# A change to a kernel

A Trainium2 kernel in raw Bass for eight cores. Each change is traced through the code before it is run; then its result is given, and at the end why.

## The reference

~~~python
import jax, jax.numpy as jnp
from jax import lax
import numpy as np
D_MODEL = 1024
BATCH = 16
SEQ = 2048
DEPTH = 2
N_A_LAYERS = DEPTH // 2
N_B_LAYERS = DEPTH - N_A_LAYERS
CHUNK = 64
EPS = 1e-6
NEG_INF = -1e30
HEADS_A = 16
HEAD_DIM_A = D_MODEL // HEADS_A
LEFT_CHUNKS = 8
BAND = (LEFT_CHUNKS + 1) * CHUNK
MAX_REL = 128
HEADS_B = D_MODEL // 128
NOPE_DIM = 128
ROPE_DIM = 64
V_DIM = 128
Q_LORA = 768
KV_LORA = 256
ROPE_THETA = 10000.0
Q_BLOCK = 128
D_FF = ((8 * D_MODEL // 3 + 127) // 128) * 128
kernel_name = "yoco_chunked_relpos_mla_macaron"
def rms_norm(x, g):
    xf = x.astype(jnp.float32)
    y = xf * lax.rsqrt(jnp.mean(xf * xf, axis=-1, keepdims=True) + EPS)
    return (y * g.astype(jnp.float32)).astype(x.dtype)
def swiglu(h, w_in, w_out):
    u = h @ w_in
    return (jax.nn.silu(u[..., :D_FF]) * u[..., D_FF:]) @ w_out
def rope_tables(seq_len):
    half = ROPE_DIM // 2
    freqs = ROPE_THETA ** (-jnp.arange(half, dtype=jnp.float32) / half)
    ang = jnp.arange(seq_len, dtype=jnp.float32)[:, None] * freqs[None, :]
    return jnp.cos(ang), jnp.sin(ang)
def apply_rope(x, cos, sin):
    half = ROPE_DIM // 2
    cos = cos.astype(x.dtype)
    sin = sin.astype(x.dtype)
    x1, x2 = x[..., :half], x[..., half:]
    return jnp.concatenate([x1 * cos - x2 * sin, x2 * cos + x1 * sin], axis=-1)
def chunked_relpos_attention(h, w_qkv, w_o, rel_table):
    B, S, _ = h.shape
    nc = S // CHUNK
    qkv = (h @ w_qkv).reshape(B, S, 3, HEADS_A, HEAD_DIM_A)
    q, k, v = qkv[:, :, 0], qkv[:, :, 1], qkv[:, :, 2]
    pad = LEFT_CHUNKS * CHUNK
    kp = jnp.pad(k, ((0, 0), (pad, 0), (0, 0), (0, 0)))
    vp = jnp.pad(v, ((0, 0), (pad, 0), (0, 0), (0, 0)))
    qi = jnp.arange(CHUNK)[:, None]
    kj = jnp.arange(BAND)[None, :]
    rel_idx = jnp.clip(pad + qi - kj, -MAX_REL, MAX_REL) + MAX_REL
    bias = rel_table[:, rel_idx].astype(jnp.float32)
    q_chunks = jnp.moveaxis(q.reshape(B, nc, CHUNK, HEADS_A, HEAD_DIM_A), 1, 0)
    scale = HEAD_DIM_A ** -0.5
    def one_chunk(args):
        qc, c = args
        start = c * CHUNK
        kb = lax.dynamic_slice_in_dim(kp, start, BAND, axis=1)
        vb = lax.dynamic_slice_in_dim(vp, start, BAND, axis=1)
        s = jnp.einsum('bqhd,bkhd->bhqk', qc, kb).astype(jnp.float32) * scale + bias
        valid = kj >= pad - start
        s = jnp.where(valid[None, None], s, NEG_INF)
        p = jax.nn.softmax(s, axis=-1).astype(vb.dtype)
        return jnp.einsum('bhqk,bkhd->bqhd', p, vb)
    out = lax.map(one_chunk, (q_chunks, jnp.arange(nc)))
    out = jnp.moveaxis(out, 0, 1).reshape(B, S, HEADS_A * HEAD_DIM_A)
    return out @ w_o
def mla_shared_kv(h_kv, w_down, latent_norm, w_up, cos, sin):
    B, S, _ = h_kv.shape
    ckr = h_kv @ w_down
    c_kv = rms_norm(ckr[..., :KV_LORA], latent_norm)
    k_rope = apply_rope(ckr[..., KV_LORA:], cos, sin)
    kv = (c_kv @ w_up).reshape(B, S, HEADS_B, NOPE_DIM + V_DIM)
    return kv[..., :NOPE_DIM], k_rope, kv[..., NOPE_DIM:]
def mla_attention(h, w_dq, q_norm, w_uq, w_o, k_nope, k_rope, v, cos, sin):
    B, S, _ = h.shape
    cq = rms_norm(h @ w_dq, q_norm)
    q = (cq @ w_uq).reshape(B, S, HEADS_B, NOPE_DIM + ROPE_DIM)
    q_nope = q[..., :NOPE_DIM]
    q_rope = apply_rope(q[..., NOPE_DIM:], cos[:, None], sin[:, None])
    nb = S // Q_BLOCK
    qn_blocks = jnp.moveaxis(q_nope.reshape(B, nb, Q_BLOCK, HEADS_B, NOPE_DIM), 1, 0)
    qr_blocks = jnp.moveaxis(q_rope.reshape(B, nb, Q_BLOCK, HEADS_B, ROPE_DIM), 1, 0)
    key_chunk = jnp.arange(S) // CHUNK
    scale = (NOPE_DIM + ROPE_DIM) ** -0.5
    def one_block(args):
        qn, qr, bidx = args
        s = (jnp.einsum('bqhd,bkhd->bhqk', qn, k_nope)
             + jnp.einsum('bqhr,bkr->bhqk', qr, k_rope)).astype(jnp.float32) * scale
        q_chunk = (bidx * Q_BLOCK + jnp.arange(Q_BLOCK)) // CHUNK
        mask = key_chunk[None, :] <= q_chunk[:, None]
        s = jnp.where(mask[None, None], s, NEG_INF)
        p = jax.nn.softmax(s, axis=-1).astype(v.dtype)
        return jnp.einsum('bhqk,bkhd->bqhd', p, v)
    out = lax.map(one_block, (qn_blocks, qr_blocks, jnp.arange(nb)))
    out = jnp.moveaxis(out, 0, 1).reshape(B, S, HEADS_B * V_DIM)
    return out @ w_o
def setup_inputs(seed: int = 0) -> dict:
    key = jax.random.key(seed)
    ks = jax.random.split(key, 24)
    def w(k, shape, fan_in):
        return jax.random.normal(k, shape, jnp.float32) * fan_in ** -0.5
    def gain(k, shape):
        return 1.0 + 0.05 * jax.random.normal(k, shape, jnp.float32)
    return {
        "x": jax.random.normal(ks[0], (BATCH, SEQ, D_MODEL), jnp.float32),
        "ffn1_norm": gain(ks[1], (DEPTH, D_MODEL)),
        "ffn1_w_in": w(ks[2], (DEPTH, D_MODEL, 2 * D_FF), D_MODEL),
        "ffn1_w_out": w(ks[3], (DEPTH, D_FF, D_MODEL), D_FF),
        "mix_norm": gain(ks[4], (DEPTH, D_MODEL)),
        "ffn2_norm": gain(ks[5], (DEPTH, D_MODEL)),
        "ffn2_w_in": w(ks[6], (DEPTH, D_MODEL, 2 * D_FF), D_MODEL),
        "ffn2_w_out": w(ks[7], (DEPTH, D_FF, D_MODEL), D_FF),
        "a_w_qkv": w(ks[8], (N_A_LAYERS, D_MODEL, 3 * HEADS_A * HEAD_DIM_A), D_MODEL),
        "a_rel_bias": 0.5 * jax.random.normal(ks[9], (N_A_LAYERS, HEADS_A, 2 * MAX_REL + 1), jnp.float32),
        "a_w_o": w(ks[10], (N_A_LAYERS, HEADS_A * HEAD_DIM_A, D_MODEL), HEADS_A * HEAD_DIM_A),
        "kv_norm": gain(ks[11], (D_MODEL,)),
        "kv_w_down": w(ks[12], (D_MODEL, KV_LORA + ROPE_DIM), D_MODEL),
        "kv_latent_norm": gain(ks[13], (KV_LORA,)),
        "kv_w_up": w(ks[14], (KV_LORA, HEADS_B * (NOPE_DIM + V_DIM)), KV_LORA),
        "b_w_dq": w(ks[15], (N_B_LAYERS, D_MODEL, Q_LORA), D_MODEL),
        "b_q_norm": gain(ks[16], (N_B_LAYERS, Q_LORA)),
        "b_w_uq": w(ks[17], (N_B_LAYERS, Q_LORA, HEADS_B * (NOPE_DIM + ROPE_DIM)), Q_LORA),
        "b_w_o": w(ks[18], (N_B_LAYERS, HEADS_B * V_DIM, D_MODEL), HEADS_B * V_DIM),
        "final_norm": gain(ks[19], (D_MODEL,)),
    }
def reference(x, ffn1_norm, ffn1_w_in, ffn1_w_out, mix_norm, ffn2_norm, ffn2_w_in,
              ffn2_w_out, a_w_qkv, a_rel_bias, a_w_o, kv_norm, kv_w_down,
              kv_latent_norm, kv_w_up, b_w_dq, b_q_norm, b_w_uq, b_w_o, final_norm):
    S = x.shape[1]
    cos, sin = rope_tables(S)
    h = x
    k_nope = k_rope = v_shared = None
    for layer in range(DEPTH):
        h = h + 0.5 * swiglu(rms_norm(h, ffn1_norm[layer]), ffn1_w_in[layer], ffn1_w_out[layer])
        hn = rms_norm(h, mix_norm[layer])
        if layer < N_A_LAYERS:
            h = h + chunked_relpos_attention(hn, a_w_qkv[layer], a_w_o[layer], a_rel_bias[layer])
        else:
            li = layer - N_A_LAYERS
            h = h + mla_attention(hn, b_w_dq[li], b_q_norm[li], b_w_uq[li], b_w_o[li],
                                  k_nope, k_rope, v_shared, cos, sin)
        h = h + 0.5 * swiglu(rms_norm(h, ffn2_norm[layer]), ffn2_w_in[layer], ffn2_w_out[layer])
        if layer == N_A_LAYERS - 1:
            k_nope, k_rope, v_shared = mla_shared_kv(rms_norm(h, kv_norm), kv_w_down,
                                                     kv_latent_norm, kv_w_up, cos, sin)
    return rms_norm(h, final_norm)
~~~

## The kernel

This version passes the check below. Parts that the changes do not touch are left out, as marked.

~~~python
# ... lines 1 to 5 stand in the diff
F32 = mybir.dt.float32
BF16 = mybir.dt.bfloat16
AF = mybir.ActivationFunctionType
ALU = mybir.AluOpType
NCORES = 8
D = 1024
S = 2048
# ... lines 13 to 16 left out
NJ = 22
# ... lines 18 to 23 left out
G_KV = 48
# ... lines 25 to 33 left out
class R:
    __slots__ = ('n', 'lw', 'rd')
    def __init__(self, n=''):
        self.n = n
        self.lw = None
        self.rd = []
class Op:
    __slots__ = ('eng', 'fn', 'deps', 'pos', 'chan', 'cidx', 'inc', 'cnt', 'rdeps')
class Sched:
    def __init__(self):
        self.ops = {e: [] for e in ENGS}
        self.chans = {}
    def add(self, eng, fn, rd=(), wr=(), chan=None):
        op = Op()
        op.eng = eng
        op.fn = fn
# ... lines 50 to 53 left out
        deps = set()
# ... lines 55 to 61 left out
        op.deps = deps
# ... lines 63 to 89 left out
    def emit(self, nc, stack, final_chans):
# ... lines 91 to 98 left out
        for e in ENGS:
# ... lines 100 to 104 left out
            sems[e] = stack.enter_context(nc.semaphore('s_' + e))
        csems = {}
        for ch in self.chans:
            csems[ch] = stack.enter_context(nc.semaphore('c_' + ch))
        ops = self.ops
        chans = self.chans
        def body_for(e):
            def body(eng):
# ... lines 113 to 132 left out
                if e == 'sp':
                    for ch in final_chans:
                        eng.wait_ge(csems[ch], 16 * chans[ch][0])
# ... lines 136 to 142 left out
def _pc(w, c):
    n = w.shape[1]
    return np.ascontiguousarray(w.reshape(c, 128, n).transpose(1, 0, 2)).reshape(128, c * n)
def build_weight_tiles(inp):
    tiles = []
    index = {}
    def put(name, arr):
        index[name] = len(tiles)
        tiles.append(arr)
# ... lines 152 to 160 left out
    for a in range(8):
        qk = np.concatenate([wqkv[:, a * 128:(a + 1) * 128], wqkv[:, 1024 + a * 128:1024 + (a + 1) * 128]], axis=1)
        put(('a', 'qk', a), _pc(qk, 8))
        put(('a', 'v', a), _pc(wqkv[:, 2048 + a * 128:2048 + (a + 1) * 128], 8))
    awo = inp['a_w_o'][0]
    for i in range(8):
        put(('a', 'o', i), _pc(awo[:, i * 128:(i + 1) * 128], 8))
    wd = inp['kv_w_down']
# ... lines 169 to 188 stand in the diff
    blob = np.zeros((len(tiles), 128, WT), np.float32)
    widths = {}
    for name, k in index.items():
        a = tiles[k]
        blob[k, :, :a.shape[1]] = a
        widths[name] = a.shape[1]
    return blob, index, widths
def tile_index():
# ... lines 197 to 199 left out
    def put(name, w):
        nonlocal k
        index[name] = k
        widths[name] = w
        k += 1
    for f in range(4):
        for j in range(NJ):
            put(('f', f, 'in', j), 2048)
        for i in range(8):
            put(('f', f, 'out', i), 2816)
    for a in range(8):
        put(('a', 'qk', a), 2048)
        put(('a', 'v', a), 1024)
# ... lines 213 to 223 stand in the diff
def build_consts(inp):
    def g8(v):
        return v.reshape(-1, 128).T
    gains = np.zeros((128, NG), np.float32)
    gains[:, 0:8] = g8(inp['ffn1_norm'][0])
# ... lines 229 to 237 left out
    tab = inp['a_rel_bias'][0]
# ... lines 239 to 243 left out
    bias = tab[:, idx]
    bias = bias.reshape(8, 2, 128, 2, 128).transpose(0, 2, 1, 3, 4)
    bias = np.ascontiguousarray(bias).reshape(8, 128, 512).astype(np.float32)
    half = 32
    freqs = (10000.0 ** (-np.arange(half, dtype=np.float32) / half)).astype(np.float32)
# ... lines 249 to 256 stand in the diff
    windex, wwidth, ntiles = tile_index()
    xT = nc.dram_tensor("xT", [D, T], F32, kind="ExternalInput").ap()
    wblob = nc.dram_tensor("wblob", [ntiles, 128, WT], F32, kind="ExternalInput").ap()
# ... lines 260 to 267 stand in the diff
    sch = Sched()
    stack = ExitStack()
# ... lines 270 to 277 stand in the diff
        wbf = [(sb_alloc("wbf%d" % i, [128, WT], BF16), R()) for i in range(4)]
        rstd = [(sb_alloc("rstd%d" % i, [128, 512], F32), R()) for i in range(2)]
        sg = [(sb_alloc("sg%d" % i, [128, 512], F32), R()) for i in range(2)]
        gains = sb_alloc("gains_sb", [128, NG], F32)
        gR = R()
        cvec = sb_alloc("cvec_sb", [128, 16], F32)
        cvR = R()
        ones = sb_alloc("ones_sb", [128, 128], BF16)
        onesR = R()
# ... lines 287 to 293 stand in the diff
        ones32 = sb_alloc("ones32_sb", [128, 128], F32)
        ones32R = R()
        sch.add('pool', lambda e: e.memset(ones32[:], 1.0), wr=[ones32R])
        ident = sb_alloc("ident_sb", [128, 128], BF16)
        identR = R()
# ... lines 299 to 303 left out
        def nxt(name, n):
            v = cnt.get(name, 0)
            cnt[name] = v + 1
            return v % n
        arena_rs = []
        fence_ops = []
        def new_stage():
# ... lines 311 to 317 left out
            for d in ops:
                k = ('c', d.chan) if d.chan is not None else d.eng
                key = d.cidx if d.chan is not None else d.pos
                if k not in best or key > best[k][0]:
                    best[k] = (key, d)
            for d in fence_ops:
                k = ('c', d.chan) if d.chan is not None else d.eng
                key = d.cidx if d.chan is not None else d.pos
# ... lines 326 to 330 left out
            cur32[0] = 0
        cur16 = [0]
        cur32 = [0]
        def AR(name=''):
            r = R(name)
# ... lines 336 to 341 stand in the diff
            assert cur16[0] <= A16N, cur16[0]
            return arena16[:, o:o + n]
        def a32(n):
            o = cur32[0]
# ... lines 346 to 353 stand in the diff
                sch.add('act', lambda e: e.activation(out, out, AF.Exp, scale=-1.0), wr, wr)
            else:
                sch.add('dve', lambda e: e.reciprocal(out, in_), rd, wr)
        def dma(out, in_, rd, wr, chan):
            return sch.add('sp', lambda e: e.dma_start(out=out, in_=in_), rd, wr, chan)
        steps = []
        def step(tiles, fn):
            steps.append((tiles, fn))
        def issue_tile(name, k):
# ... lines 363 to 365 left out
            wb, wbR = wbf[bi]
            src = wblob[windex[name], :, 0:w]
# ... lines 368 to 381 left out
        def xview(x, i, sb):
            return x[i * 128:(i + 1) * 128, sb * 512:(sb + 1) * 512]
        def norm_core(x3, xR, C, gcol, out3, outR, n, sq, defer=None):
# ... lines 385 to 414 left out
        def load_norm(src, srcR, sb, gcol, out3, outR, sq):
            k = nxt('xn', 2)
            xs, xR = xn[k]
            x3 = xs[:].rearrange('p (c t) -> p c t', c=8)
            dma(x3, src.rearrange('(c p) t -> p c t', p=128)[:, :, sb * 512:(sb + 1) * 512],
                list(srcR[sb]), [xR], 'xn%d' % k)
            norm_core(x3, xR, 8, gcol, out3, outR, float(D), sq)
# ... lines 422 to 441 left out
                def fn(_w):
                    for s in range(NSF):
                        load_norm(src, srcR, b * NSF + s, gcol, st['hn'][:, :, s * 512:(s + 1) * 512],
                                  st['hnR'][s], st['sq'])
# ... lines 446 to 468 left out
                def fn(w):
                    wb, wR = w[0]
                    w3 = wb[:, 0:2816].rearrange('p (j n) -> p j n', j=NJ)
                    for s in range(NSF):
                        sb = b * NSF + s
                        k = nxt('ob', 3)
                        po, poR = P[4 + k]
                        for j in range(NJ):
                            MM(po[:], w3[:, j, :], st['act'][:, j, s * 512:(s + 1) * 512], j == 0, j == NJ - 1,
                               [wR, st['actR'][s]], [poR])
                        resid(po[:], poR, src, srcR, dst, dstR, i, sb, 0.5)
                        for _ in range(2):
                            if pend:
                                pend.pop(0)()
                    if i == 7:
                        while pend:
                            pend.pop(0)()
# ... lines 486 to 514 left out
                def fn(_w):
                    for s_ in ss:
                        sb = b * NSF + s_
                        k = nxt('xn', 2)
                        xs, xR = xn[k]
                        x3 = xs[:].rearrange('p (c t) -> p c t', c=8)
                        dma(x3, src.rearrange('(c p) t -> p c t', p=128)[:, :, sb * 512:(sb + 1) * 512],
                            list(srcR[sb]), [xR], 'xn%d' % k)
                        slots[(b, s_)] = k
                return fn
            def nm_fn(b, s_):
                def fn(_w):
                    xs, xR = xn[slots[(b, s_)]]
                    x3 = xs[:].rearrange('p (c t) -> p c t', c=8)
                    norm_core(x3, xR, 8, gcol, st['hn'][:, :, s_ * 512:(s_ + 1) * 512], st['hnR'][s_],
                              float(D), st['sq'], pend if b > 0 else None)
# ... lines 531 to 596 left out
        def a_stage(seq, src, srcR, dst, dstR):
# ... lines 598 to 657 left out
            def prologue_fn(w):
                for g in proj_groups(0, w):
                    g()
            step([('a', 'qk', 0), ('a', 'v', 0)], prologue_fn)
            def pair_fn(a):
                def fn(w):
# ... lines 664 to 715 left out
                    def pv_(u):
# ... lines 717 to 724 left out
                        pd, pdR = P[7] if ob == 0 else P[0]
                        MM(po[:, c0:c1], v3[:, kt, :], pT[:, c0:c1], first, last, [vR, pTR], [poR])
                        MM(pd[:, c0:c1], ones[:], pT[:, c0:c1], first, last, [onesR, pTR], [pdR])
                        if last:
                            rk = nxt('rstd', 2)
                            rd_, rdR = rstd[rk]
                            RCP(rd_[pl, :], pd[pl, :], [pdR], [rdR], 'dve' if hh == 0 else 'act')
                            ao = st['ao']
# ... lines 733 to 737 left out
                    gi = 0
                    for u in range(len(units)):
# ... lines 740 to 743 left out
                        while gi < want:
                            nxt_groups[gi]()
                            gi += 1
                return fn
            for a in range(8):
# ... lines 749 to 754 stand in the diff
            scale = float(192 ** -0.5)
# ... lines 756 to 778 stand in the diff
                st['cqR'] = [AR() for _ in range(4)]
# ... lines 780 to 831 stand in the diff
                    load_norm(src, srcR, t0 + sbl, G_MIX[1], st['ao'][:, :, sbl * 512:(sbl + 1) * 512],
                              st['aoR'][sbl], st['sq'])
            step([], qnorm_fn)
            def dq_fn(w):
                hn = st['ao']
                for sbl in range(4):
                    cs = slice(sbl * 512, (sbl + 1) * 512)
                    xk = nxt('xn', 2)
                    xs, xR = xn[xk]
                    x3 = xs[:].rearrange('p (c t) -> p c t', c=8)
# ... lines 842 to 947 stand in the diff
        stages = []
        stages.append(lambda dst, dR: ffn_stage(0, xT, xR_in, dst, dR, G_FFN1[0], False))
        stages.append(lambda dst, dR: [a_stage(q, xs_d[0], xsR[0], dst, dR) for q in range(NSEQ)])
        stages.append(lambda dst, dR: ffn_stage(1, xs_d[1], xsR[1], dst, dR, G_FFN2[0], False))
        stages.append(lambda dst, dR: ffn_stage(2, xs_d[2], xsR[2], dst, dR, G_FFN1[1], False))
# ... lines 953 to 962 left out
        for tiles, fn in steps:
# ... lines 964 to 967 left out
        for m, (tiles, fn) in enumerate(steps):
            a = first_tile[m]
            lim = min(len(tile_seq), a + 4)
            while nissued < lim:
# ... lines 972 to 978 stand in the diff
        stats['maxchan'] = max(v[0] for v in sch.chans.values())
        stats['nsem'] = len(sch.chans) + 5
    return nc, stats
def make_in_maps(inputs):
    inp = {k: np.asarray(v, dtype=np.float32) for k, v in inputs.items()}
# ... lines 984 to 986 left out
    gains, cvec, bias, cosT, sinT = build_consts(inp)
# ... lines 988 to 994 left out
def kernel(**inputs):
    in_maps = make_in_maps(inputs)
    nc, _ = build_program()
# ... lines 998 to 1002 left out
    return np.concatenate(outs, axis=0).astype(np.float32)
~~~

## The check

Each version is built for the chip and then run in the instruction-level simulator with its race detector on. The run must end, and the outputs must be finite and agree with the reference within bounds. A version can fail by a data race, a semaphore race, a deadlock, NaN or inf, wrong values, a read of memory that it has not written, or a refusal by the build. The simulator fills memory that was never written with NaN and refuses most reads of bytes that still belong to an earlier tile.

## Change 1, to the kernel above

~~~diff
--- before.py
+++ after.py
@@ -1,5 +1,6 @@
 import numpy as np
 from contextlib import ExitStack
+from functools import partial
 import concourse.bass as bass
 import concourse.mybir as mybir
 from concourse.bass_utils import run_bass_kernel_spmd
@@ -169,20 +170,20 @@
     put(('b', 'dckv'), _pc(wd[:, 0:256], 8))
     perm = np.concatenate([np.arange(32, 64), np.arange(0, 32)])
     rope = wd[:, 256:320]
-    put(('b', 'drope'), _pc(np.concatenate([rope, rope[:, perm]], axis=1), 8))
+    put(('b', 'drope'), _pc(np.concatenate([rope, rope, rope[:, perm], rope[:, perm]], axis=1), 8))
     wdq = inp['b_w_dq'][0]
     for m in range(3):
         put(('b', 'dq', m), _pc(wdq[:, m * 256:(m + 1) * 256], 8))
-    wup = inp['kv_w_up']
-    wuq = inp['b_w_uq'][0]
-    for h in range(8):
-        wk = _pc(wup[:, h * 256:h * 256 + 128], 2)
-        wv = _pc(wup[:, h * 256 + 128:h * 256 + 256], 2)
-        wqn = _pc(wuq[:, h * 192:h * 192 + 128], 6)
-        qr = wuq[:, h * 192 + 128:h * 192 + 192]
-        wqr = _pc(qr, 6)
-        wqs = _pc(qr[:, perm], 6)
-        put(('b', 'head', h), np.concatenate([wk, wv, wqn, wqr, wqs], axis=1))
+    wup = inp['kv_w_up'].reshape(256, 8, 2, 128)
+    wuq = inp['b_w_uq'][0].reshape(768, 8, 192)
+    for h in range(0, 8, 2):
+        wk = _pc(wup[:, h:h + 2, 0].reshape(256, 256), 2)
+        wv = _pc(wup[:, h:h + 2, 1].reshape(256, 256), 2)
+        qr = wuq[:, h:h + 2, 128:192]
+        wqr = _pc(qr.reshape(768, 128), 6)
+        wqs = _pc(qr[:, :, perm].reshape(768, 128), 6)
+        put(('b', 'kvr', h // 2), np.concatenate([wk, wv, wqr, wqs], axis=1))
+        put(('b', 'qn', h // 2), _pc(wuq[:, h:h + 2, 0:128].reshape(768, 256), 6))
     bwo = inp['b_w_o'][0]
     for i in range(8):
         put(('b', 'o', i), _pc(bwo[:, i * 128:(i + 1) * 128], 8))
@@ -213,11 +214,12 @@
     for i in range(8):
         put(('a', 'o', i), 1024)
     put(('b', 'dckv'), 2048)
-    put(('b', 'drope'), 1024)
+    put(('b', 'drope'), 2048)
     for m in range(3):
         put(('b', 'dq', m), 2048)
-    for h in range(8):
-        put(('b', 'head', h), 2048)
+    for h in range(4):
+        put(('b', 'kvr', h), 2560)
+        put(('b', 'qn', h), 1536)
     for i in range(8):
         put(('b', 'o', i), 1024)
     return index, widths, k
@@ -249,8 +251,8 @@
     ang = np.arange(S, dtype=np.float32)[:, None] * freqs[None, :]
     cos = np.cos(ang).astype(np.float32).T
     sin = np.sin(ang).astype(np.float32).T
-    cosT = np.ascontiguousarray(np.concatenate([cos, cos], axis=0))
-    sinT = np.ascontiguousarray(np.concatenate([-sin, sin], axis=0))
+    cosT = np.ascontiguousarray(np.concatenate([cos, cos, cos, cos], axis=0))
+    sinT = np.ascontiguousarray(np.concatenate([-sin, sin, -sin, sin], axis=0))
     return gains, cvec, bias, cosT, sinT
 def build_program(upto=99):
     nc = bass.Bass("TRN2", target_bir_lowering=False)
@@ -260,8 +262,8 @@
     gains_d = nc.dram_tensor("gains", [128, NG], F32, kind="ExternalInput").ap()
     cvec_d = nc.dram_tensor("cvec", [128, 16], F32, kind="ExternalInput").ap()
     bias_d = nc.dram_tensor("biasA", [8, 128, 512], F32, kind="ExternalInput").ap()
-    cos_d = nc.dram_tensor("cosT", [64, S], F32, kind="ExternalInput").ap()
-    sin_d = nc.dram_tensor("sinT", [64, S], F32, kind="ExternalInput").ap()
+    cos_d = nc.dram_tensor("cosT", [128, S], F32, kind="ExternalInput").ap()
+    sin_d = nc.dram_tensor("sinT", [128, S], F32, kind="ExternalInput").ap()
     ident_d = nc.dram_tensor("ident", [128, 128], F32, kind="ExternalInput").ap()
     outT = nc.dram_tensor("outT", [D, T], F32, kind="ExternalOutput").ap()
     xs_d = [nc.dram_tensor("xs%d" % i, [D, T], F32, kind="Internal").ap() for i in range(6)]
@@ -270,8 +272,6 @@
     with stack:
         def sb_alloc(name, shape, dt):
             return stack.enter_context(nc.sbuf_tensor(name, shape, dt))
-        def ps_alloc(name):
-            return stack.enter_context(nc.psum_tensor(name, [128, 512], F32))
         xn = [(sb_alloc("xn%d" % i, [128, 8 * 512], F32), R()) for i in range(2)]
         rr = [(sb_alloc("rr%d" % i, [128, 512], F32), R()) for i in range(3)]
         stg = [(sb_alloc("stg%d" % i, [128, WT], F32), R()) for i in range(3)] if CAST != 'dma' else None
@@ -287,7 +287,11 @@
         A16N = 66560 if CAST == 'dma' else 48128
         arena16 = sb_alloc("arena16", [128, A16N], BF16)
         arena32 = sb_alloc("arena32", [128, 2048], F32)
-        P = [(ps_alloc("ps%d" % i), R()) for i in range(8)]
+        psum = stack.enter_context(nc.psum_tensor("ps", [128, 4096], F32))
+        P = [(psum[:, i * 512:(i + 1) * 512], R()) for i in range(8)]
+        def bank_pair(i):
+            return psum[:, i * 512:(i + 2) * 512].rearrange('p (h t) -> p h t', h=2), [P[i][1], P[i + 1][1]]
+        rcs = [(stack.enter_context(nc.sbuf_tensor("rc%d" % i, [128, 8], F32)), R()) for i in range(2)]
         sch.add('sp', lambda e: e.dma_start(out=gains[:], in_=gains_d), wr=[gR], chan='gains')
         sch.add('sp', lambda e: e.dma_start(out=cvec[:], in_=cvec_d), wr=[cvR], chan='cvec')
         sch.add('pool', lambda e: e.memset(ones[:], 1.0), wr=[onesR])
@@ -336,6 +340,13 @@
             r.rd = list(fence_ops)
             arena_rs.append(r)
             return r
+        def AR_over(olds):
+            r = AR()
+            for o in olds:
+                if o.lw is not None:
+                    r.rd.append(o.lw)
+                r.rd.extend(o.rd)
+            return r
         def a16(n):
             o = cur16[0]
             cur16[0] += n
@@ -346,8 +357,15 @@
             cur32[0] += n
             assert cur32[0] <= 2048
             return arena32[:, o:o + n]
-        def MM(out, lhsT, rhs, start, stop, rd, wr):
-            sch.add('pe', lambda e: e.matmul(out, lhsT, rhs, start=start, stop=stop), rd, wr)
+        def MM(out, lhsT, rhs, start, stop, rd, wr, skip=False):
+            sch.add('pe', lambda e: e.matmul(out, lhsT, rhs, start=start, stop=stop, skip_group_check=skip), rd, wr)
+        last_fill = [None]
+        def fill(ap, value, rd, wr):
+            op = sch.add('pool', lambda e: e.memset(ap, value), rd, wr)
+            key = (ap.start_partition, ap.partition_size)
+            if last_fill[0] is not None and last_fill[0][0] != key:
+                op.deps.add(last_fill[0][1])
+            last_fill[0] = (key, op)
         def RCP(out, in_, rd, wr, mode=None):
             if (mode or RECIP) == 'act':
                 sch.add('act', lambda e: e.activation(out, in_, AF.Ln), rd, wr)
@@ -749,6 +767,53 @@
                 step([('a', 'qk', a + 1), ('a', 'v', a + 1)] if a + 1 < 8 else [], pair_fn(a))
             for i in range(8):
                 step([('a', 'o', i)], wo_fn(st, i, src, srcR, dst, dstR, t0))
+        def wo_steps(st, wkey, src, srcR, dst, dstR, t0):
+            slots = [xn[k // 8][0][:, (k % 8) * 512:(k % 8 + 1) * 512] for k in range(16)]
+            order = [(i, sbl) for i in range(8) for sbl in range(4)]
+            ws = {}
+            def begin():
+                ws['R'] = [R() for _ in range(16)]
+                for k in range(16):
+                    xR = xn[k // 8][1]
+                    ws['R'][k].lw = xR.lw
+                    ws['R'][k].rd = list(xR.rd)
+                for n in range(16):
+                    load(n)
+            def load(n):
+                if n < len(order):
+                    i, sbl = order[n]
+                    k = n % 16
+                    dma(slots[k], xview(src, i, t0 + sbl), [srcR[t0 + sbl][i]], [ws['R'][k]], 'wl%d' % k)
+            def out_fn(i):
+                def fn(w):
+                    wb, wR = w[0]
+                    w3 = wb[:, 0:1024].rearrange('p (a n) -> p a n', a=8)
+                    ao = st['ao']
+                    for sbl in range(4):
+                        n = i * 4 + sbl
+                        k = n % 16
+                        po, poR = P[nxt('wob', 8)]
+                        for a in range(8):
+                            MM(po[:], w3[:, a, :], ao[:, a, sbl * 512:(sbl + 1) * 512], a == 0, a == 7,
+                               [wR, st['aoR'][sbl]], [poR])
+                        r, rR = slots[k], ws['R'][k]
+                        sch.add('dve', lambda e, r=r, po=po: e.tensor_tensor(r, po[:], r, ALU.add), [poR, rR], [rR])
+                        dma(xview(dst, i, t0 + sbl), r, [rR], [dstR[t0 + sbl][i]], 'ws%d' % k)
+                        if n >= 8:
+                            load(n + 8)
+                    if i == 7:
+                        for k in range(16):
+                            xR = xn[k // 8][1]
+                            if k % 8 == 0:
+                                xR.lw = None
+                                xR.rd = []
+                            if ws['R'][k].lw is not None:
+                                xR.rd.append(ws['R'][k].lw)
+                            xR.rd.extend(ws['R'][k].rd)
+                return fn
+            for i in range(8):
+                step([wkey + (i,)], out_fn(i))
+            return begin
         def b_stage(seq, kvsrc, kvsrcR, src, srcR, dst, dstR):
             st = {}
             t0 = seq * 4
@@ -756,23 +821,20 @@
             def load_tab(sbl):
                 tk = nxt('tab', 2)
                 tb, tbR = st['tab'][tk]
-                dma(tb[0:64, 0:512], cos_d[:, sbl * 512:(sbl + 1) * 512], [], [tbR], 'tab%d' % tk)
-                dma(tb[0:64, 512:1024], sin_d[:, sbl * 512:(sbl + 1) * 512], [], [tbR], 'tab%d' % tk)
+                dma(tb[:, 0:512], cos_d[:, sbl * 512:(sbl + 1) * 512], [], [tbR], 'tab%d' % tk)
+                dma(tb[:, 512:1024], sin_d[:, sbl * 512:(sbl + 1) * 512], [], [tbR], 'tab%d' % tk)
                 return tb, tbR
-            def rope_out(pr, prR, psw, pswR, tb, tbR, out_ap, outR):
-                if nxt('ropet', 2) == 0:
-                    (t1, t1R), (t2, t2R) = sg[0], sg[1]
-                else:
-                    (t1, t1R), (t2, t2R) = rstd[0], rstd[1]
-                sch.add('dve', lambda e: e.tensor_tensor(t1[0:64, :], pr[0:64, :], tb[0:64, 0:512], ALU.mult),
-                        [prR, tbR], [t1R])
-                sch.add('dve', lambda e: e.tensor_tensor(t2[0:64, :], psw[0:64, :], tb[0:64, 512:1024], ALU.mult),
-                        [pswR, tbR], [t2R])
-                sch.add('dve', lambda e: e.tensor_tensor(out_ap, t1[0:64, :], t2[0:64, :], ALU.add),
-                        [t1R, t2R], [outR])
+            def rope_part(part, p, pR, tb, tbR):
+                t, tR = (sg, rstd)[part][st['rope'] % 2]
+                sch.add('dve', lambda e: e.tensor_tensor(t[:], p[:], tb[:, part * 512:(part + 1) * 512], ALU.mult),
+                        [pR, tbR], [tR])
+            def rope_sum(out_ap, outR):
+                (t1, t1R), (t2, t2R) = sg[st['rope'] % 2], rstd[st['rope'] % 2]
+                st['rope'] += 1
+                sch.add('dve', lambda e: e.tensor_tensor(out_ap, t1[:], t2[:], ALU.add), [t1R, t2R], [outR])
             def setup(_w):
                 new_stage()
-                st['sq'] = [(a16(4096).rearrange('p (c t) -> p c t', c=8), AR()) for _ in range(2)]
+                st['rope'] = 0
                 st['ao'] = a16(8 * S).rearrange('p (c t) -> p c t', c=8)
                 st['aoR'] = [AR() for _ in range(4)]
                 st['cq'] = a16(6 * S).rearrange('p (c t) -> p c t', c=6)
@@ -780,52 +842,49 @@
                 st['ckv'] = a16(2 * S).rearrange('p (c t) -> p c t', c=2)
                 st['ckvR'] = [AR() for _ in range(4)]
                 st['kr'] = (a16(S), AR())
-                st['kn'] = (a16(S), AR())
-                st['vh'] = (a16(S).rearrange('p (t n) -> p t n', n=128), AR())
-                st['qn'] = (a16(S), AR())
-                st['qr'] = (a16(S), AR())
-                st['pT'] = [(a16(512), AR()) for _ in range(3)]
-                for nm in ('kr', 'qr'):
-                    buf, bR = st[nm]
-                    sch.add('pool', (lambda buf: lambda e: e.memset(buf[64:128, :], 0.0))(buf), [], [bR])
+                st['osb'] = [(a16(1024).rearrange('p (i d) -> p i d', i=8), AR()) for _ in range(2)]
+                st['base'] = cur16[0]
+                st['sq'] = [(a16(4096).rearrange('p (c t) -> p c t', c=8), AR()) for _ in range(2)]
+                st['hkv'] = a16(8 * S).rearrange('p (c t) -> p c t', c=8)
+                st['hkvR'] = [AR() for _ in range(4)]
                 st['tab'] = [(a32(1024), AR()) for _ in range(2)]
                 for sbl in range(4):
-                    load_norm(kvsrc, kvsrcR, t0 + sbl, G_KV, st['ao'][:, :, sbl * 512:(sbl + 1) * 512],
-                              st['aoR'][sbl], st['sq'])
+                    load_norm(kvsrc, kvsrcR, t0 + sbl, G_KV, st['hkv'][:, :, sbl * 512:(sbl + 1) * 512],
+                              st['hkvR'][sbl], st['sq'])
             step([], setup)
             def ckv_fn(w):
                 wb, wR = w[0]
                 w3 = wb[:, 0:2048].rearrange('p (c n) -> p c n', c=8)
-                hn = st['ao']
+                hn = st['hkv']
                 for sbl in range(4):
                     cs = slice(sbl * 512, (sbl + 1) * 512)
                     xk = nxt('xn', 2)
                     xs, xR = xn[xk]
                     x3 = xs[:].rearrange('p (c t) -> p c t', c=8)
                     for m in range(2):
-                        k = nxt('pj', 2)
-                        pp, ppR = P[k]
+                        pp, ppR = P[nxt('pj', 2)]
                         for c in range(8):
                             MM(pp[:], w3[:, c, m * 128:(m + 1) * 128], hn[:, c, cs], c == 0, c == 7,
-                               [wR, st['aoR'][sbl]], [ppR])
-                        sch.add('dve', lambda e, pp=pp, m=m, x3=x3: e.tensor_copy(x3[:, m, :], pp[:]), [ppR], [xR])
+                               [wR, st['hkvR'][sbl]], [ppR])
+                        sch.add('act', lambda e, pp=pp, m=m, x3=x3: e.activation(x3[:, m, :], pp[:], AF.Copy),
+                                [ppR], [xR])
                     norm_core(x3[:, 0:2, :], xR, 2, G_LAT, st['ckv'][:, :, cs], st['ckvR'][sbl], 256.0, st['sq'])
             step([('b', 'dckv')], ckv_fn)
             def krope_fn(w):
                 wb, wR = w[0]
-                w3 = wb[:, 0:1024].rearrange('p (c n) -> p c n', c=8)
-                hn = st['ao']
+                w3 = wb[:, 0:2048].rearrange('p (c n) -> p c n', c=8)
+                hn = st['hkv']
                 kr, krR = st['kr']
                 for sbl in range(4):
                     cs = slice(sbl * 512, (sbl + 1) * 512)
                     tb, tbR = load_tab(sbl)
-                    pr, prR = P[2]
-                    psw, pswR = P[3]
-                    for c in range(8):
-                        MM(pr[0:64, :], w3[:, c, 0:64], hn[:, c, cs], c == 0, c == 7, [wR, st['aoR'][sbl]], [prR])
-                    for c in range(8):
-                        MM(psw[0:64, :], w3[:, c, 64:128], hn[:, c, cs], c == 0, c == 7, [wR, st['aoR'][sbl]], [pswR])
-                    rope_out(pr, prR, psw, pswR, tb, tbR, kr[0:64, cs], krR)
+                    for part in range(2):
+                        pp, ppR = P[2 + part]
+                        for c in range(8):
+                            MM(pp[:], w3[:, c, part * 128:(part + 1) * 128], hn[:, c, cs], c == 0, c == 7,
+                               [wR, st['hkvR'][sbl]], [ppR])
+                        rope_part(part, pp, ppR, tb, tbR)
+                    rope_sum(kr[:, cs], krR)
             step([('b', 'drope')], krope_fn)
             def qnorm_fn(_w):
                 for sbl in range(4):
@@ -842,106 +901,172 @@
                     for m in range(6):
                         wb, wR = w[m // 2]
                         w3 = wb[:, 0:2048].rearrange('p (c n) -> p c n', c=8)
-                        k = nxt('pj', 2)
-                        pp, ppR = P[k]
+                        pp, ppR = P[nxt('pj', 2)]
                         for c in range(8):
                             MM(pp[:], w3[:, c, (m % 2) * 128:(m % 2 + 1) * 128], hn[:, c, cs], c == 0, c == 7,
                                [wR, st['aoR'][sbl]], [ppR])
-                        sch.add('dve', lambda e, pp=pp, m=m, x3=x3: e.tensor_copy(x3[:, m, :], pp[:]), [ppR], [xR])
+                        sch.add('act', lambda e, pp=pp, m=m, x3=x3: e.activation(x3[:, m, :], pp[:], AF.Copy),
+                                [ppR], [xR])
                     norm_core(x3[:, 0:6, :], xR, 6, G_QN, st['cq'][:, :, cs], st['cqR'][sbl], 768.0, st['sq'])
             step([('b', 'dq', 0), ('b', 'dq', 1), ('b', 'dq', 2)], dq_fn)
-            def head_fn(h):
+            def proj_groups(hp, w, banks):
+                (wa, waR), (wn, wnR) = w
+                wk = wa[:, 0:512].rearrange('p (c n) -> p c n', c=2)
+                wv = wa[:, 512:1024].rearrange('p (c n) -> p c n', c=2)
+                wr = wa[:, 1024:2560].rearrange('p (s c n) -> p s c n', s=2, c=6)
+                wq = wn[:, 0:1536].rearrange('p (c n) -> p c n', c=6)
+                ckv, cq = st['ckv'], st['cq']
+                (kn, knR), (vv, vvR), (qn, qnR), (qr, qrR) = st['heads'][hp % 2]
+                groups = []
+                def bank():
+                    return P[banks[nxt('bpj', 4) % len(banks)]]
+                for sbl in range(4):
+                    cs = slice(sbl * 512, (sbl + 1) * 512)
+                    cR = st['ckvR'][sbl]
+                    qR_ = st['cqR'][sbl]
+                    def g_k(hh, cs=cs, cR=cR):
+                        pp, ppR = bank()
+                        for c in range(2):
+                            MM(pp[:], wk[:, c, hh * 128:(hh + 1) * 128], ckv[:, c, cs], c == 0, c == 1, [waR, cR], [ppR])
+                        sch.add('dve', lambda e: e.tensor_copy(kn[:, hh, cs], pp[:]), [ppR], [knR])
+                    def g_v(half, sbl=sbl, cR=cR):
+                        pp, ppR = bank()
+                        kt = sbl * 4 + half * 2
+                        for t in range(2):
+                            tok = slice((kt + t) * 128, (kt + t + 1) * 128)
+                            for c in range(2):
+                                MM(pp[:, t * 256:(t + 1) * 256], ckv[:, c, tok], wv[:, c, :], c == 0, c == 1,
+                                   [waR, cR], [ppR])
+                        sch.add('dve', lambda e: e.tensor_copy(
+                            vv[:, kt:kt + 2, :, 0:128], pp[:].rearrange('p (t h n) -> p t h n', t=2, h=2)),
+                            [ppR], [vvR])
+                    def g_q(hh, cs=cs, qR_=qR_):
+                        pp, ppR = bank()
+                        for c in range(6):
+                            MM(pp[:], wq[:, c, hh * 128:(hh + 1) * 128], cq[:, c, cs], c == 0, c == 5, [wnR, qR_], [ppR])
+                        sch.add('dve', lambda e: e.tensor_copy(qn[:, hh, cs], pp[:]), [ppR], [qnR])
+                    def g_r(part, cs=cs, qR_=qR_, sbl=sbl):
+                        if part == 0:
+                            st['tb'] = load_tab(sbl)
+                        pp, ppR = bank()
+                        for c in range(6):
+                            MM(pp[:], wr[:, part, c, :], cq[:, c, cs], c == 0, c == 5, [waR, qR_], [ppR])
+                        rope_part(part, pp, ppR, *st['tb'])
+                        if part == 1:
+                            rope_sum(qr[:, cs], qrR)
+                    groups += [partial(g_k, 0), partial(g_k, 1), partial(g_v, 0), partial(g_v, 1),
+                               partial(g_q, 0), partial(g_q, 1), partial(g_r, 0), partial(g_r, 1)]
+                return groups
+            def prologue_fn(w):
+                olds = st['hkvR'] + [r for _, r in st['sq']]
+                cur16[0] = st['base']
+                st['heads'] = []
+                for _ in range(2):
+                    kn = (a16(2 * S).rearrange('p (h t) -> p h t', h=2), AR_over(olds))
+                    vv = (a16(16 * 2 * 130).rearrange('p (t h n) -> p t h n', h=2, n=130), AR_over(olds))
+                    qn = (a16(2 * S).rearrange('p (h t) -> p h t', h=2), AR_over(olds))
+                    qr = (a16(S), AR_over(olds))
+                    st['heads'].append((kn, vv, qn, qr))
+                    fill(vv[0][:, :, :, 128:130], 1.0, [], [vv[1]])
+                for g in proj_groups(0, w, [4, 5, 6, 7]):
+                    g()
+            step([('b', 'kvr', 0), ('b', 'qn', 0)], prologue_fn)
+            items = []
+            for hp in range(4):
+                for Q in range(4):
+                    for kt in range(4 * Q + 4):
+                        items.append(('u', hp, Q, kt))
+            tposes = []
+            n = 0
+            while n < len(items):
+                if items[n][0] == 'u' and items[n][3] == 4 * items[n][2] + 3:
+                    at = min(n + 4, len(items))
+                    items.insert(at, ('t', items[n][1], items[n][2], 0))
+                n += 1
+            pT = [(rr[k][0][:].bitcast(BF16).rearrange('p (h t) -> p h t', h=2), rr[k][1]) for k in range(3)]
+            def pre(n):
+                if n >= len(items):
+                    return
+                kind, hp, Q, kt = items[n]
+                s2, sRs = bank_pair(2 * (n % 2))
+                if kind == 't':
+                    osb, osR = st['osb'][(4 * hp + Q) % 2]
+                    for i in range(8):
+                        MM(s2[:, i // 4, (i % 4) * 128:(i % 4 + 1) * 128], osb[:, i, :], ident[:], True, True,
+                           [osR, identR], [sRs[i // 4]])
+                    ao = st['ao']
+                    sch.add('act', lambda e: e.activation(
+                        ao[:, 2 * hp:2 * hp + 2, Q * 512:(Q + 1) * 512], s2[:, :, :], AF.Copy), sRs, [st['aoR'][Q]])
+                    return
+                (kn, knR), _, (qn, qnR), (qr, qrR) = st['heads'][hp % 2]
+                kr, krR = st['kr']
+                c0 = max(kt - 4 * Q, 0) * 128
+                qs = slice(Q * 512 + c0, (Q + 1) * 512)
+                ks = slice(kt * 128, (kt + 1) * 128)
+                for hh in range(2):
+                    MM(s2[:, hh, c0:512], kn[:, hh, ks], qn[:, hh, qs], True, False, [knR, qnR], [sRs[hh]])
+                for hh in range(2):
+                    pl = slice(hh * 64, hh * 64 + 64)
+                    MM(s2[:, hh, c0:512], kr[pl, ks], qr[pl, qs], False, True, [krR, qrR], [sRs[hh]])
+                p2, pR = pT[n % 3]
+                sch.add('act', lambda e: e.activation(p2[:, :, c0:512], s2[:, :, c0:512], AF.Exp, scale=scale),
+                        sRs, [pR])
+                if kt >= 4 * Q:
+                    fill(p2[64:128, :, c0:c0 + 64], 0.0, [], [pR])
+            def post(n):
+                kind, hp, Q, kt = items[n]
+                if kind == 't':
+                    return
+                _, (vv, vvR), _, _ = st['heads'][hp % 2]
+                p2, pR = pT[n % 3]
+                j0 = max(kt - 4 * Q, 0)
+                for hh in range(2):
+                    for j in range(j0, 4):
+                        i = hh * 4 + j
+                        po, poR = P[4 + i // 3]
+                        k = (i % 3) * 129
+                        MM(po[:, k:k + 129], p2[:, hh, j * 128:(j + 1) * 128], vv[:, kt, hh, 0:129],
+                           kt == 0 and i % 3 == 0, kt == 4 * Q + j, [vvR, pR], [poR], True)
+                if kt == 4 * Q + 3:
+                    osb, osR = st['osb'][(4 * hp + Q) % 2]
+                    rc, rcR = rcs[(4 * hp + Q) % 2]
+                    for b in range(3):
+                        po, poR = P[4 + b]
+                        m = min(8 - 3 * b, 3)
+                        p3 = po[:, 0:m * 129].rearrange('p (i c) -> p i c', c=129)
+                        r3 = rc[:, 3 * b:3 * b + m].unsqueeze(2)
+                        sch.add('dve', lambda e, p3=p3, r3=r3: e.reciprocal(r3, p3[:, :, 128:129]), [poR], [rcR])
+                        sch.add('dve', lambda e, p3=p3, r3=r3, b=b, m=m: e.tensor_tensor(
+                            osb[:, 3 * b:3 * b + m, :], p3[:, :, 0:128], r3.to_broadcast([128, m, 128]), ALU.mult),
+                            [poR, rcR], [osR])
+            wo_begin = []
+            def pair_fn(hp):
                 def fn(w):
-                    wb, wR = w[0]
-                    wk = wb[:, 0:256].rearrange('p (c n) -> p c n', c=2)
-                    wv = wb[:, 256:512].rearrange('p (c n) -> p c n', c=2)
-                    wqn = wb[:, 512:1280].rearrange('p (c n) -> p c n', c=6)
-                    wqr = wb[:, 1280:1664].rearrange('p (c n) -> p c n', c=6)
-                    wqs = wb[:, 1664:2048].rearrange('p (c n) -> p c n', c=6)
-                    ckv = st['ckv']
-                    cq = st['cq']
-                    kn, knR = st['kn']
-                    vh, vhR = st['vh']
-                    qn, qnR = st['qn']
-                    qr, qrR = st['qr']
-                    kr, krR = st['kr']
-                    for sbl in range(4):
-                        cs = slice(sbl * 512, (sbl + 1) * 512)
-                        cR = st['ckvR'][sbl]
-                        qR_ = st['cqR'][sbl]
-                        k = nxt('pj', 2)
-                        pp, ppR = P[k]
-                        for c in range(2):
-                            MM(pp[:], wk[:, c, :], ckv[:, c, cs], c == 0, c == 1, [wR, cR], [ppR])
-                        sch.add('act', lambda e, pp=pp, cs=cs: e.activation(kn[:, cs], pp[:], AF.Copy), [ppR], [knR])
-                        k = nxt('pj', 2)
-                        pp, ppR = P[k]
-                        for tt in range(4):
-                            tok = slice(sbl * 512 + tt * 128, sbl * 512 + (tt + 1) * 128)
-                            for c in range(2):
-                                MM(pp[:, tt * 128:(tt + 1) * 128], ckv[:, c, tok], wv[:, c, :], c == 0, c == 1,
-                                   [wR, cR], [ppR])
-                        sch.add('act', lambda e, pp=pp, sbl=sbl: e.activation(
-                            vh[:, sbl * 4:(sbl + 1) * 4, :], pp[:].rearrange('p (t n) -> p t n', n=128), AF.Copy),
-                            [ppR], [vhR])
-                        k = nxt('pj', 2)
-                        pp, ppR = P[k]
-                        for c in range(6):
-                            MM(pp[:], wqn[:, c, :], cq[:, c, cs], c == 0, c == 5, [wR, qR_], [ppR])
-                        sch.add('act', lambda e, pp=pp, cs=cs: e.activation(qn[:, cs], pp[:], AF.Copy), [ppR], [qnR])
-                        tb, tbR = load_tab(sbl)
-                        pr, prR = P[2] if sbl % 2 == 0 else P[6]
-                        psw, pswR = P[3] if sbl % 2 == 0 else P[7]
-                        for c in range(6):
-                            MM(pr[0:64, :], wqr[:, c, :], cq[:, c, cs], c == 0, c == 5, [wR, qR_], [prR])
-                        for c in range(6):
-                            MM(psw[0:64, :], wqs[:, c, :], cq[:, c, cs], c == 0, c == 5, [wR, qR_], [pswR])
-                        rope_out(pr, prR, psw, pswR, tb, tbR, qr[0:64, cs], qrR)
-                    units = [(Q, kt) for Q in range(4) for kt in range(4 * Q + 4)]
-                    def scores(u):
-                        Q, kt = units[u]
-                        c0 = max(kt - 4 * Q, 0) * 128
-                        kb = u % 3
-                        sp_, spR = (P[4], P[5], P[0])[kb]
-                        qs = slice(Q * 512 + c0, (Q + 1) * 512)
-                        MM(sp_[:, c0:512], kn[:, kt * 128:(kt + 1) * 128], qn[:, qs], True, False,
-                           [knR, qnR], [spR])
-                        MM(sp_[:, c0:512], kr[:, kt * 128:(kt + 1) * 128], qr[:, qs], False, True,
-                           [krR, qrR], [spR])
-                        pT, pTR = st['pT'][kb]
-                        sch.add('act', lambda e: e.activation(pT[:, c0:512], sp_[:, c0:512], AF.Exp, scale=scale),
-                                [spR], [pTR])
-                        if kt >= 4 * Q:
-                            sch.add('pool', lambda e: e.memset(pT[64:128, c0:c0 + 64], 0.0), [], [pTR])
-                    def pv_(u):
-                        Q, kt = units[u]
-                        c0 = max(kt - 4 * Q, 0) * 128
-                        kb = u % 3
-                        pT, pTR = st['pT'][kb]
-                        nkt = 4 * Q + 4
-                        po, poR = P[6] if Q % 2 == 0 else P[2]
-                        pd, pdR = P[7] if Q % 2 == 0 else P[3]
-                        MM(po[:, c0:512], vh[:, kt, :], pT[:, c0:512], kt == 0, kt == nkt - 1, [vhR, pTR], [poR])
-                        MM(pd[:, c0:512], ones[:], pT[:, c0:512], kt == 0, kt == nkt - 1, [onesR, pTR], [pdR])
-                        if kt == nkt - 1:
-                            rk = nxt('rstd', 2)
-                            rd_, rdR = rstd[rk]
-                            RCP(rd_[:], pd[:], [pdR], [rdR])
-                            ao = st['ao']
-                            sch.add('dve', lambda e: e.tensor_tensor(
-                                ao[:, h, Q * 512:(Q + 1) * 512], po[:], rd_[:], ALU.mult),
-                                [poR, rdR], [st['aoR'][Q]])
-                    scores(0)
-                    scores(1)
-                    for u in range(len(units)):
-                        if u + 2 < len(units):
-                            scores(u + 2)
-                        pv_(u)
+                    groups = proj_groups(hp + 1, w, [7]) if hp + 1 < 4 else []
+                    mine = [n for n in range(len(items)) if items[n][1] == hp and items[n][0] == 'u']
+                    nexts = [n for n in range(len(items)) if items[n][1] == hp + 1 and items[n][0] == 'u']
+                    lo = mine[0] if hp else 0
+                    hi = nexts[0] if nexts else len(items)
+                    if hp == 0:
+                        pre(0)
+                        pre(1)
+                    if hp == 3:
+                        wo_begin[0]()
+                    gi = 0
+                    for n in range(lo, hi):
+                        if n == hi - 2:
+                            while gi < len(groups):
+                                groups[gi]()
+                                gi += 1
+                        pre(n + 2)
+                        if gi < len(groups):
+                            groups[gi]()
+                            gi += 1
+                        post(n)
                 return fn
-            for h in range(8):
-                step([('b', 'head', h)], head_fn(h))
-            for i in range(8):
-                step([('b', 'o', i)], wo_fn(st, i, src, srcR, dst, dstR, t0))
+            for hp in range(4):
+                step([('b', 'kvr', hp + 1), ('b', 'qn', hp + 1)] if hp + 1 < 4 else [], pair_fn(hp))
+            wo_begin.append(wo_steps(st, ('b', 'o'), src, srcR, dst, dstR, t0))
         xR_in = dram_rs()
         xsR = [dram_rs() for _ in range(6)]
         outR = dram_rs()
@@ -972,7 +1097,7 @@
                 issued[nissued] = issue_tile(tile_seq[nissued], nissued)
                 nissued += 1
             fn([issued[a + k] for k in range(len(tiles))])
-        final_chans = [ch for ch in sch.chans if ch.startswith('rs') or ch.startswith('fo') or ch.startswith('xs')]
+        final_chans = [ch for ch in sch.chans if ch.startswith(('rs', 'fo', 'xs', 'ws'))]
         sch.emit(nc, stack, final_chans)
         stats = {e: len(sch.ops[e]) for e in ENGS}
         stats['maxcnt'] = {e: max([op.cnt for op in sch.ops[e]] + [0]) for e in ENGS}
~~~

### Trace

1. The hunks in order.
- Host tiles: `drope` doubles to 2048 columns; `head` becomes `kvr` (2560) and `qn` (1536), per head pair.
- Tables `cosT`, `sinT`: 128 rows.
- PSUM: one `[128, 4096]` tensor, `P` as slices, `bank_pair`; `rcs` adds 2 x 32 bytes of SBUF.
- Helpers: `AR_over`, `MM(skip)`, `fill` on pool.
- `wo_steps`: 16 slots in `xn`, channels `wl0..15` and `ws0..15`.
- `b_stage`: `hkv`, `osb`, `heads` over old bytes, `rr` as bf16 `pT`, banks 0-3 scores, 4-6 PV, 7 projections, an `items` list with 't' entries.
- `final_chans` gains `ws`.

2. Do the weight layouts match their views? `kvr` is 512 + 512 + 768 + 768 = 2560, below WT of at least 2816. `wr` views 1024:2560 as (s=2, c=6, n=128), which is `wqr` then `wqs`. `drope` part 0 is rope twice, part 1 the swapped form twice, and the tables repeat over 128 rows. `kr[64:128]` thus duplicates `kr[0:64]`, as head 1 needs. These agree.

3. Does the arena fit? The old stage took 8192+16384+12288+4096+10240+1536 = 52736 elements, above 48128, so the passing code ran with 66560. New base: 16384+12288+4096+2048+2048 = 36864. With `sq` and `hkv`: 61440. With heads, 2 x (4096+4160+4096+2048) = 28800: 65664. It fits. `a32` is 2048 exactly.
SBUF outside: `xn` 32768, `rr` 6144, `wbf` 22528, `rstd`+`sg` 8192, arenas 133120+8192, consts 1088 plus gains near 288, `rcs` 64. The sum is near 212384 of about 212,800 bytes, if the omitted lines allocate nothing. Growth is only 64 bytes.

4. Do the heads race with `sq` and `hkv`? `AR_over(olds)` puts each old `lw` and every reader into `rd`. `prologue_fn` is traced after `dq_fn`, the last user of `sq`. The `fill` of columns 128:130 precedes `g_v` through `vvR`. The ones column 128 is therefore written before PV reads `0:129`.

5. Are the PV groups safe in shared banks? At `kt == 0`, j0 = 0, so i runs 0..7. Start is set at i = 0, 3, 6, the first write of banks 4, 5, 6. Each start clears the bank's bits; i = 1, 2, 4, 5, 7 then overwrite, and later kt add, as the Trainium skill's PSUM page describes for disjoint columns. Columns end at 387 of 512. The next Q's first matmul waits on the DVE reads through `poR`.

6. Do the 64-row score matmuls collide? hh=0 uses rows 0-63 into one bank, hh=1 rows 64-127 into the neighbouring bank. Different row tiles target different banks. The exp and the copy read two banks in one ACT instruction; the advanced page allows a multi-bank read. The Pool `fill` writes only SBUF `p2`, ordered by `pR`.

7. Do projections for hp+1 land before use? There are 32 groups; hp = 0 has 40 units plus 't' items. Any remainder is drained at `n == hi - 2`, before `pre(hi)`. Buffer `(hp+1) % 2` was last read by posts of hp-1, traced earlier. The weight views live in two of four `wbf` slots while the next two load.

8. Does `wo_steps` overwrite a slot too soon? n = 0..15 load up front. At n = 8, `load(16)` takes slot 0, whose store was traced at n = 0, with dependency through `ws['R'][0]`. The last is n = 23, `load(31)`. At i = 7 the readers and writers return to `xn`'s R objects. The final waits include `ws`.

9. Does each 't' item follow the data it transposes? `pre('t')` reads `osb[(4*hp+Q) % 2]`, which `post` of unit kt = 4Q+3 writes. Let L be that unit's index. The item goes to `min(n + 4, len(items))`. First trip: hp 0, Q 0, L = 3, so it stands at 7. `pre(7)` is issued in loop n = 5, after `post(3)`. Good. At a pair border, hp 0, Q 3: the item stands at L+4, and `pre(L+4)` comes in loop L+2, in the next pair's step, after `post(L)`. Good. The gap must be at least 3, because `pre(n + 2)` stands ahead of `post(n)`.

10. Last trip: hp 3, Q 3. The item for Q 2 was already inserted among Q 3's units. L is now `len(items) - 1`, so `at = min(L + 4, L + 1) = L + 1`. `hi = len(items) = L + 2`. In loop n = L-1 the code calls `pre(L + 1)`, the 't' item. `post(L - 1)` and then, one iteration later, `post(L)` follow. Only `post(L)` holds `if kt == 4 * Q + 3`, which writes `osb` for (3, 3). The transpose is thus traced before its data.

11. What does that early transpose read? Index (4*3+3) % 2 = 1. The previous writer of `osb[1]` is (3, 1), index 13. `osR` orders the PE read after that write and orders `post(L)`'s write after the read. No race and no unwritten bytes arise. The ACT copy stores query block 1's output into `ao[:, 6:8, 1536:2048]`. No later item writes those columns; `post(L+1)` returns at once. `out_fn` then multiplies the stale values for sbl = 3.

12. Is the size visible? Two of eight heads are wrong for the last 512 tokens of each sequence. The values are attention averages over many keys, so they are small beside the residual, but they belong to other queries. They differ systematically from the right ones. Whether the bounds are tight enough is not printed; that is the main doubt.

13. Weighing: allocation, accumulation flags, slots and overlaid buffers close on the printed lines. The clamped insertion of the final 't' is certain on every schedule, ordered and finite. The forecast is wrong values in heads 6 and 7 of the last query block. A pass remains possible only if the bounds are loose enough to hide it.

Verdict before the run: it gives wrong values (chance of passing: 24 in 100).

### Result

The version gave wrong values.

~~~text
output 0 (16, 2048, 1024): relative error 2.477e-02 (under 2e-2 is asked for); farthest at (1, 1664, 1000): -2.085700511932373 for -1.7282342910766602
~~~

## Trying a fix

Step 10 found it: the clamp in `at = min(n + 4, len(items))` puts the last transpose ahead of its data. Token 1664 at (1, 1664, 1000) lies in block Q = 3, tokens 1536 to 2047, and 2.477e-02 exceeds 2e-2. A repair must restore the insertion distance.

~~~diff
--- before.py
+++ after.py
@@ -977,5 +977,5 @@
                     for kt in range(4 * Q + 4):
                         items.append(('u', hp, Q, kt))
-            tposes = []
+            items += [('n', 3, 3, 0)] * 3
             n = 0
             while n < len(items):
@@ -989,4 +989,6 @@
                     return
                 kind, hp, Q, kt = items[n]
+                if kind == 'n':
+                    return
                 s2, sRs = bank_pair(2 * (n % 2))
                 if kind == 't':
@@ -1016,5 +1018,5 @@
             def post(n):
                 kind, hp, Q, kt = items[n]
-                if kind == 't':
+                if kind != 'u':
                     return
                 _, (vv, vvR), _, _ = st['heads'][hp % 2]
~~~

Three empty items follow the last unit L, so its transpose stands at L + 4 and `pre(L + 4)` is issued in loop L + 2, after `post(L)` has written `osb`. Earlier items keep their places, and no memory or channel is added. The projection groups are absent for hp 3. The remaining risk is a second numerical error, or a rounding level already near 2e-2; the location inside the last query block speaks against a wider fault. Chance of passing: 91 in 100.

The patched version passed the check.

The run confirms the cause and the patch, though not on a chip. The patch cures the fault: three empty items set the transpose back to L + 4, where it reads the finished block.

"A repair must restore the insertion distance" is too strong: with the clamp left in place, it would also do to trace the last transpose, `pre(L + 1)`, after `post(L)`. Swapping `pre(n + 2)` and `post(n)` within one trip would not be enough, because `pre(L + 1)` would then follow only `post(L - 1)`. The patch leaves the order of all units as it was and undoes no part of the change.

## Why change 1 failed

The rule comes from `pair_fn`: `pre(n + 2)` is traced ahead of `post(n)`, so a 't' item has to stand at least 3 places after its unit. `R` dependencies follow the order of tracing and keep a wrong order faithfully, without a race.

Before the change `pv_` wrote `ao` directly, right after the last accumulation, and no deferred transpose existed.

A chip would compute the same stale block, because the wrong order is in the program itself (not run).

The trace in hindsight. The forecast before the first run was right. Steps 9 and 10 decided it and hold: the first gives the distance that is needed, the second the place where the clamp breaks it. Step 11 also holds on the stale source and the affected columns.

The result settles step 12's doubt: the error exceeds the bound, though narrowly. Step 3's byte total rested on left-out allocations and an estimate for gains; the version was built and ran, so space was not the obstacle. The patched version passed, so no second fault in the change shows under the check.

To carry over. When a software-pipelined loop issues `pre(n + 2)` ahead of `post(n)` from a list with inserted consumer items, work out the last insertion by hand: a clamp at the list's end can trace the consumer before its producer. In a buffer that was written earlier, this gives stale finite data and no race.
